# A change to a kernel

A Trainium2 kernel in Tile for eight cores. Each change is traced through the code before it is run; then its result is given, and at the end why.

## The inputs

From the reference program:

~~~python
D_MODEL = 1024
BATCH = 1
SEQ = 256
DEPTH = 1
D_A = D_MODEL // 2
GMLP_GROUPS = 4
GMLP_CHUNK = 128
D_B = D_MODEL // 2
CONV_WIDTH = 31
HEAD_DIM = 64
N_HEADS = D_MODEL // 128
D_C = N_HEADS * HEAD_DIM
MOBA_BLOCK = 256
MOBA_TOPK = 3
Q_CHUNK = 128
N_BRANCH = 3
D_BRANCH = 512
W_IN_COLS = 3 * D_A + 3 * D_B + 4 * D_C + N_BRANCH * D_MODEL
ALPHA = (2 * DEPTH) ** 0.25
BETA = (8 * DEPTH) ** -0.25
LN_EPS = 1e-5
kernel_name = "hybrid_gmlp_conformer_moba_deepnorm"
_first_inputs = setup_float32
_narrow_inputs = setup_float32
~~~

The reference program's inputs, by name, type and shape, before any split over the cores:

~~~text
x: bfloat16 [1, 256, 1024]
w_in: bfloat16 [1, 1024, 8192]
sg_w: bfloat16 [1, 4, 128, 128]
sg_b: bfloat16 [1, 4, 128]
v_ln_g: bfloat16 [1, 512]
v_ln_b: bfloat16 [1, 512]
conv_w: bfloat16 [1, 31, 512]
conv_b: bfloat16 [1, 512]
cv_ln_g: bfloat16 [1, 512]
cv_ln_b: bfloat16 [1, 512]
w_branch: bfloat16 [1, 3, 512, 1024]
w_out: bfloat16 [1, 1024, 1024]
ln_g: bfloat16 [1, 1024]
ln_b: bfloat16 [1, 1024]
~~~

## The kernel

This version passes the check below.

~~~python
import numpy as np
from concourse import mybir, bass
DT = mybir.dt.bfloat16
F32 = mybir.dt.float32
ALU = mybir.AluOpType
ACTF = mybir.ActivationFunctionType
A2 = 2.0 * 2.0 ** 0.25
A_HI = 2.375
A_LO = A2 - A_HI
ALL = ("core_a", "core_b", "hbm")
def input_shard_spec():
    return {
        "sg_w": (None, ("core_a", "core_b"), None, None),
        "sg_b": (None, ("core_a", "core_b"), None),
        "v_ln_g": (None, ALL),
        "v_ln_b": (None, ALL),
        "conv_w": (None, None, ALL),
        "conv_b": (None, ALL),
        "cv_ln_g": (None, ALL),
        "cv_ln_b": (None, ALL),
    }
def kernel(tc, ins, outs):
    with tc.manual_schedule():
        body(tc, ins, outs)
def body(tc, ins, outs):
    nc = tc.nc
    V, S, G, P = nc.vector, nc.scalar, nc.gpsimd, nc.tensor
    alpha = 2.0 ** 0.25
    x, out = ins["x"][0], outs[0][0]
    w_in, w_br, w_out = ins["w_in"][0], ins["w_branch"][0], ins["w_out"][0]
    slopes = 2.0 ** -np.arange(1, 9)
    krow_d = nc.inline_tensor((8.0 * slopes[:, None] * np.arange(256)[None, :]).astype(np.float32), name="alibi_rows")
    with tc.sbuf_pool(name="sb", bufs=1) as sb, tc.psum_pool(name="ps", bufs=1) as ps:
        def T(shape, name, dt=DT):
            return sb.tile(shape, dt, name=name)
        def PS(shape, name, dt=F32):
            return ps.tile(shape, dt, name=name, tag="sm", bufs=7)
        xs = T([128, 2, 1024], "xs")
        xT = T([128, 8, 256], "xT")
        w0 = T([128, 8, 512], "w0")
        wB = T([128, 8, 2, 64], "wB")
        wU = T([128, 8, 2, 64], "wU")
        wG = T([128, 8, 2, 64], "wG")
        wM = T([128, 8, 2, 64], "wM")
        wb = T([128, 3, 4, 2, 64], "wb")
        wo = T([128, 1024], "wo")
        xr = T([32, 1024], "xr")
        krow32 = T([1, 256], "krow32", F32)
        krow = T([1, 256], "krow")
        sgw = T([128, 128], "sgw")
        sgb = T([1, 128], "sgb")
        vb_row = T([1, 64], "vb_row")
        cb_row = T([1, 64], "cb_row")
        cvb_row = T([1, 64], "cvb_row")
        vg_bc = T([128, 64], "vg_bc")
        cvg_bc = T([128, 64], "cvg_bc")
        cwt = T([32, 64], "cwt")
        lng = T([128, 256], "lng")
        lnb = T([128, 256], "lnb")
        ident = T([128, 128], "ident")
        maskd = T([128, 128], "maskd")
        fold = T([128, 64], "fold")
        f16 = T([128, 2, 32], "f16")
        ones = T([1, 128], "ones")
        onesc = T([128, 1], "onesc")
        gm = T([128, 128], "gm", F32)
        nhalf = T([128, 2], "nhalf", F32)
        epst = T([128, 1], "epst", F32)
        Gt = T([128, 288], "Gt")
        warm = T([128, 512], "warm")
        junk = T([128, 1], "junk", F32)
        hsb = T([128, 4, 256], "hsb")
        rc = T([64, 8, 256], "rc")
        st_a, st_b = T([128, 12], "st_a", F32), T([128, 12], "st_b", F32)
        sr_a, sr_b = T([128, 8, 12], "sr_a", F32), T([128, 8, 12], "sr_b", F32)
        ybr = [T([64, 256], f"ybr{n}") for n in range(3)]
        ev = [T([128, 4, 256], f"ev{n}") for n in range(3)]
        mixed = T([128, 256], "mixed")
        prt = T([128, 4, 512], "prt")
        rp = T([128, 4, 512], "rp")
        fin = T([128, 256], "fin")
        fa = T([128, 8, 256], "fa")
        q_, k_, cv_, cg_ = [rc[:, i, :] for i in range(4)]
        wps = ps.tile([128, 512], F32, name="wps", tag="wps", bufs=1)
        def fill(n, w=256):
            for _ in range(n):
                P.matmul(out=wps[:, 0:w], lhsT=warm[:, 0:128], rhs=warm[:, 0:w], start=True, stop=True)
        xv = x.rearrange("(t p) d -> p t d", p=128)
        S.dma_start(out=xs[:, :, 0:512], in_=xv[:, :, 0:512])
        pid = nc.sync.partition_id()
        outs_sh = [rc[:], sr_a[:], sr_b[:], ev[0][:], ev[1][:], ev[2][:], rp[:], fa[:]]
        with tc.collective(replica_groups=[list(range(8))], shared_outs=outs_sh, sems=11) as cc:
            sem = list(cc.sems)
            def snd(i, dst, src, kw):
                inc = cc.remote_dma_broadcast_einops(dst, src, remote_sem=sem[i], **kw)
                return lambda: cc.wait_inc(sem[i], inc, acquire=[dst])
            AG = dict(repeat="R p f -> S p R f")
            E2 = dict(repeat="R (p j) t -> S (R p) j t", sizes={"p": 16})
            V.memset(warm[:], 0.0)
            V.memset(ident[:], 1.0)
            V.memset(cwt[:], 0.0)
            V.memset(junk[:], 0.0)
            V.memset(maskd[:], 0.0)
            G.affine_select(out=ident[:], in_=ident[:], compare_op=ALU.is_equal, fill=0.0, base=0,
                            pattern=[[-1, 128]], channel_multiplier=1)
            G.dma_start(out=cwt[0:31, :], in_=ins["conv_w"][0])
            G.dma_start(out=sgw[:], in_=ins["sg_w"][0, 0])
            S.activation(out=junk[:], in_=junk[:], func=ACTF.Tanh)
            wr = w_in.rearrange("(kc p) c -> p kc c", p=128)
            col0 = pid * 512 + 6 * 512
            for a, b in ((0, 2), (2, 4), (4, 8)):
                nc.sync.dma_start(out=w0[:, a:b, :], in_=wr[:, a:b, bass.ds(col0, 512)])
                if a == 0:
                    nc.sync.dma_start(out=xs[:, :, 512:1024], in_=xv[:, :, 512:1024])
            nc.sync.dma_start(out=krow32[:], in_=krow_d[bass.ds(pid, 1), :])
            def direct(dst, tys):
                for i, ty in enumerate(tys):
                    if ty is not None:
                        nc.sync.dma_start(out=dst[:, :, i, :], in_=wr[:, :, bass.ds(pid * 64 + 512 * ty, 64)])
            direct(wB, (3, 4))
            direct(wU, (1, 0))
            V.memset(ones[:], 1.0)
            V.memset(onesc[:], 1.0)
            V.memset(Gt[:], 0.0)
            V.memset(nhalf[:], -0.5)
            V.memset(epst[:], 4e-5)
            V.memset(f16[:], 0.0)
            for i in range(4):
                V.tensor_scalar(out=gm[32 * i:32 * i + 32, :].rearrange("p (a b) -> p a b", a=4),
                                in0=ident[32 * i:32 * i + 32, 32 * i:32 * i + 32].unsqueeze(1).to_broadcast([32, 4, 32]),
                                scalar1=1.0 / 1024.0, scalar2=None, op0=ALU.mult)
            f16a = T([128, 16], "f16a", F32)
            V.tensor_reduce(out=f16a[:], in_=ident[:].rearrange("p (r t) -> p t r", r=8),
                            axis=mybir.AxisListType.X, op=ALU.add)
            for a in range(2):
                V.tensor_copy(out=f16[:, a, a:32:2], in_=f16a[:])
            i2 = T([32, 2, 32], "i2")
            V.tensor_scalar(out=i2[:, 0, :], in0=ident[0:32, 0:32], scalar1=A_HI, scalar2=None, op0=ALU.mult)
            V.tensor_scalar(out=i2[:, 1, :], in0=ident[0:32, 0:32], scalar1=A_LO, scalar2=None, op0=ALU.mult)
            V.tensor_tensor(out=fold[:], in0=ident[:, 0:64], in1=ident[:, 64:128], op=ALU.add)
            G.affine_select(out=maskd[:], in_=maskd[:], compare_op=ALU.is_ge, fill=-1e30, base=0,
                            pattern=[[-1, 128]], channel_multiplier=1)
            for t_, nm in ((sgb, "sg_b"), (vb_row, "v_ln_b"), (cb_row, "conv_b"), (cvb_row, "cv_ln_b")):
                G.dma_start(out=t_[:], in_=(ins[nm][0] if nm == "sg_b" else ins[nm][:, :]))
            G.dma_start(out=cvg_bc[:], in_=ins["cv_ln_g"][:, :].to_broadcast([128, 64]))
            G.dma_start(out=vg_bc[:], in_=ins["v_ln_g"][:, :].to_broadcast([128, 64]))
            fill(11)
            def xtr(h):
                pt = PS([128, 2, 256], "xtp", DT)
                for kc in range(2):
                    for t in range(2):
                        P.transpose(out=pt[:, kc, 128 * t:128 * t + 128],
                                    in_=xs[:, t, 128 * (2 * h + kc):128 * (2 * h + kc) + 128], identity=ident[:])
                (V.tensor_copy if h % 2 == 0 else S.copy)(out=xT[:, 2 * h:2 * h + 2, :], in_=pt[:])
            xtr(0)
            xtr(1)
            Dm = T([128, 16, 64], "Dm")
            def conv_weights():
                wTc = T([128, 16], "wTc")
                cwp = PS([64, 32], "cwp", DT)
                P.transpose(out=cwp[:], in_=cwt[:], identity=ident[0:32, 0:32])
                cwv = cwp[:].rearrange("p (m two) -> p two m", two=2)
                for k in range(2):
                    V.tensor_scalar(out=wTc[64 * k:64 * k + 64, :], in0=cwv[:, k, :], scalar1=0.5, scalar2=None, op0=ALU.mult)
                G.affine_select(out=sgw[:], in_=sgw[:], compare_op=ALU.is_ge, fill=0.0, base=0,
                                pattern=[[-1, 128]], channel_multiplier=1)
                G.tensor_tensor(out=Dm[:], in0=fold[:].unsqueeze(1).to_broadcast([128, 16, 64]),
                                in1=wTc[:].unsqueeze(2).to_broadcast([128, 16, 64]), op=ALU.mult)
            acc = [PS([128, 2, 256], f"acc{i}") for i in range(2)]
            for kc in range(8):
                if kc == 2:
                    xtr(2)
                    xtr(3)
                for g in range(4):
                    P.matmul(out=acc[g // 2][:, g % 2, :], lhsT=w0[:, kc, g:512:4], rhs=xT[:, kc, :],
                             start=(kc == 0 and g % 2 == 0), stop=(kc == 7), skip_group_check=True)
                if kc == 3:
                    conv_weights()
                    V.tensor_copy(out=krow[:], in_=krow32[:])
                if kc == 5:
                    wmT = T([128, 128], "wmT")
                    wmp = PS([128, 128], "wmp", DT)
                    P.transpose(out=wmp[:], in_=sgw[:], identity=ident[:])
                    V.tensor_copy(out=wmT[:], in_=wmp[:])
            direct(wG, (2, None))
            V.tensor_copy(out=hsb[:, 0:2, :], in_=acc[0][:])
            V.tensor_copy(out=wG[0:1, 0, 1, 0:1], in_=hsb[0:1, 1, 255:256])
            S.copy(out=hsb[:, 2:4, :], in_=acc[1][:])
            w_rc = snd(0, rc[:], hsb[:], dict(rearrange="R (S i) g t -> S (i g) R t", sizes={"i": 16}))
            direct(wG, (None, 5))
            direct(wM, (14, 15))
            def dmm(w, name, o=None, ks=range(8)):
                o = o or PS([128, 256], name)
                for kc in ks:
                    P.matmul(out=o[:], lhsT=w[:, kc, :, :].rearrange("p a b -> p (a b)"), rhs=xT[:, kc, :],
                             start=(kc == 0), stop=(kc == 7))
                return o
            bp = dmm(wB, "bp")
            thb = T([64, 256], "thb")
            S.activation(out=thb[:], in_=bp[64:128, :], func=ACTF.Tanh, scale=0.5)
            V.scalar_tensor_tensor(out=Gt[0:64, 30:286], in0=thb[:], scalar=1.0, in1=bp[0:64, :], op0=ALU.add, op1=ALU.mult)
            V.tensor_copy(out=Gt[64:128, 29:285], in_=Gt[0:64, 30:286])
            rs = T([1, 128], "rs")
            rs_p = PS([1, 128], "rs_p")
            P.matmul(out=rs_p[:], lhsT=onesc[:], rhs=wmT[:], start=True, stop=True)
            V.tensor_copy(out=rs[:], in_=rs_p[:])
            lg = PS([128, 384], "lg")
            mk = dict(skip_group_check=True, stop=False)
            P.matmul(out=lg[:, 0:128], lhsT=ident[:], rhs=maskd[:], start=True, **mk)
            P.matmul(out=lg[:, 256:384], lhsT=ident[:], rhs=maskd[:], start=False, **mk)
            P.matmul(out=lg[:, 0:128], lhsT=ones[:], rhs=krow[:, 0:128], start=False, **mk)
            P.matmul(out=lg[:, 128:384], lhsT=ones[:], rhs=krow[:], start=False, **mk)
            up = dmm(wU, "up")
            vsb, usb = T([64, 256], "vsb"), T([64, 256], "usb")
            S.copy(out=vsb[:], in_=up[0:64, :])
            S.copy(out=usb[:], in_=up[64:128, :])
            cps = PS([128, 2, 64], "cps")
            for t in range(2):
                P.matmul(out=cps[:, t, :], lhsT=ones[:], rhs=cb_row[:], start=(t == 0), stop=False, skip_group_check=True)
            for t in range(2):
                for m in range(16):
                    o = 128 * t + 2 * m
                    P.matmul(out=cps[:, t, :], lhsT=Gt[:, o:o + 128], rhs=Dm[:, m, :],
                             start=False, stop=(m == 15), skip_group_check=True)
            vtp = PS([128, 2, 64], "vtp", DT)
            for t in range(2):
                P.transpose(out=vtp[:, t, :], in_=vsb[:, 128 * t:128 * t + 128], identity=ident[0:64, 0:64])
            V.tensor_copy(out=wb[0:1, 2, 0, 0, 0:1], in_=cps[0:1, 0, 0:1])
            for n in (2, 1, 0):
                wbn = w_br[n].rearrange("(q j) c -> q j c", j=4)
                for hh in range(2):
                    nc.sync.dma_start(out=wb[:, n, :, hh, :], in_=wbn[:, :, bass.ds(pid * 64 + 512 * hh, 64)])
            for hh in range(2):
                nc.sync.dma_start(out=wo[64 * hh:64 * hh + 64, :], in_=w_out[bass.ds(pid * 64 + 512 * hh, 64), :])
            nc.sync.dma_start(out=xr[:], in_=x[bass.ds(pid * 32, 32), :])
            for t_, nm in ((lng, "ln_g"), (lnb, "ln_b")):
                nc.sync.dma_start(out=t_[:],
                                  in_=ins[nm][0].rearrange("(j f) -> j f", j=4).unsqueeze(1).to_broadcast([4, 32, 256]))
            for t in range(2):
                V.bn_stats(out=st_b[:, 6 * t:6 * t + 6], in_=cps[:, t, :])
            w_sb = snd(1, sr_b[:], st_b[:], AG)
            vt = T([128, 2, 64], "vt")
            w_rc()
            P.matmul(out=lg[:, 128:384], lhsT=q_[:, 128:256], rhs=k_[:, 0:256], start=False, stop=True, skip_group_check=True)
            P.matmul(out=lg[:, 0:128], lhsT=q_[:, 0:128], rhs=k_[:, 0:128], start=False, stop=True, skip_group_check=True)
            thc, scg = T([64, 256], "thc"), T([64, 256], "scg")
            S.activation(out=thc[:], in_=cg_, func=ACTF.Tanh, scale=0.5)
            S.copy(out=vt[:], in_=vtp[:])
            cvp = PS([128, 2, 64], "cvp", DT)
            for t in range(2):
                P.transpose(out=cvp[:, t, :], in_=cv_[:, 128 * t:128 * t + 128], identity=ident[0:64, 0:64])
            nmax = [T([128, 1], f"nmax{t}", F32) for t in range(2)]
            nm2 = [T([128, 1], f"nm2{t}", F32) for t in range(2)]
            rsum = [T([128, 1], f"rsum{t}", F32) for t in range(2)]
            rec = [T([128, 1], f"rec{t}", F32) for t in range(2)]
            pe_ = [T([128, 128 + 128 * t], f"pe{t}") for t in range(2)]
            pn = [T([128, 128 + 128 * t], f"pn{t}") for t in range(2)]
            rng = [(0, 128), (128, 384)]
            def amax(t):
                V.tensor_reduce(out=nmax[t][:], in_=lg[:, rng[t][0]:rng[t][1]], axis=mybir.AxisListType.X,
                                op=ALU.max, negate=True)
                V.tensor_scalar(out=nm2[t][:], in0=nmax[t][:], scalar1=0.125, scalar2=None, op0=ALU.mult)
            amax(1)
            for t in range(2):
                V.bn_stats(out=st_a[:, 6 * t:6 * t + 6], in_=vt[:, t, :])
            w_sa = snd(2, sr_a[:], st_a[:], AG)
            amax(0)
            V.scalar_tensor_tensor(out=scg[:], in0=thc[:], scalar=1.0, in1=cg_, op0=ALU.add, op1=ALU.mult)
            cvt = T([128, 2, 64], "cvt")
            for t in (1, 0):
                S.activation(out=pe_[t][:], in_=lg[:, rng[t][0]:rng[t][1]], func=ACTF.Exp,
                             scale=0.125, bias=nm2[t][:], accum_out=rsum[t][:])
            S.copy(out=cvt[:], in_=cvp[:])
            def norm_stats(w, sr, nm):
                w()
                mv = T([128, 2, 2], nm + "mv", F32)
                for t in range(2):
                    V.bn_aggr(out=mv[:, t, :], in_=sr[:, :, 6 * t:6 * t + 6])
                rstd = T([128, 2], nm + "rs", F32)
                V.tensor_scalar(out=rstd[:], in0=mv[:, :, 1], scalar1=1e-5, scalar2=None, op0=ALU.add)
                G.tensor_tensor(out=rstd[:], in0=rstd[:], in1=nhalf[:], op=ALU.pow)
                return mv, rstd
            def softn(t):
                V.reciprocal(out=rec[t][:], in_=rsum[t][:])
                V.tensor_scalar(out=pn[t][:], in0=pe_[t][:], scalar1=rec[t][:], scalar2=None, op0=ALU.mult)
            mvb, rsb = norm_stats(w_sb, sr_b, "b")
            softn(1)
            softn(0)
            xgb = T([128, 2, 64], "xgb")
            for t in range(2):
                V.scalar_tensor_tensor(out=xgb[:, t, :], in0=cps[:, t, :], scalar=mvb[:, t, 0:1], in1=cvg_bc[:],
                                       op0=ALU.subtract, op1=ALU.mult)
            mva, rsa = norm_stats(w_sa, sr_a, "a")
            gp = dmm(wG, "gp")
            mp = dmm(wM, "mp", ks=range(4))
            zp = PS([64, 2, 128], "zp")
            for t in range(2):
                P.matmul(out=zp[:, t, :], lhsT=vb_row[:], rhs=rs[:], start=(t == 0), **mk)
                P.matmul(out=zp[:, t, :], lhsT=ones[:, 0:64], rhs=sgb[:], start=False, **mk)
            xnp = PS([128, 256], "xnp")
            for t in range(2):
                P.matmul(out=xnp[64:128, 128 * t:128 * t + 128], lhsT=cvb_row[:], rhs=ones[:], start=(t == 0), tile_position=(0, 64), **mk)
            ths = T([128, 256], "ths")
            sg = T([128, 256], "sg")
            S.activation(out=ths[:], in_=gp[:], func=ACTF.Tanh, scale=0.5)
            fill(2)
            ptp = PS([128, 3, 128], "ptp", DT)
            for b in (1, 2, 0):
                P.transpose(out=ptp[:, b, :], in_=(pn[0][:] if b == 0 else pn[1][:, 128 * b - 128:128 * b]), identity=ident[:])
            ptb = T([128, 3, 128], "ptb")
            S.copy(out=ptb[:], in_=ptp[:])
            fill(2)
            ot = PS([64, 256], "ot")
            P.matmul(out=ot[:], lhsT=cvt[:, 0, :], rhs=ptb[:, 0:2, :], start=True, stop=False, skip_group_check=True)
            P.matmul(out=ot[:, 128:256], lhsT=cvt[:, 1, :], rhs=ptb[:, 2, :], start=False, stop=True, skip_group_check=True)
            xn = T([128, 2, 64], "xn")
            for t in range(2):
                V.tensor_scalar(out=xn[:, t, :], in0=xgb[:, t, :], scalar1=rsb[:, t:t + 1], scalar2=None, op0=ALU.mult)
            for t in range(2):
                P.matmul(out=xnp[64:128, 128 * t:128 * t + 128], lhsT=xn[:, t, :], rhs=ident[:], start=False, stop=True,
                         skip_group_check=True, tile_position=(0, 64))
            dmm(wM, "mp", mp, range(4, 8))
            V.scalar_tensor_tensor(out=sg[:], in0=ths[:], scalar=1.0, in1=gp[:], op0=ALU.add, op1=ALU.mult)
            V.scalar_tensor_tensor(out=ybr[2][:], in0=ot[:], scalar=0.5, in1=scg[:], op0=ALU.mult, op1=ALU.mult)
            w_e2 = snd(3, ev[2][:], ybr[2][:], E2)
            ta = T([128, 256], "ta")
            pg = T([128, 256], "pg")
            S.activation(out=ta[64:128, :], in_=xnp[64:128, :], func=ACTF.Tanh, scale=0.5)
            V.scalar_tensor_tensor(out=pg[64:128, :], in0=xnp[64:128, :], scalar=0.25, in1=sg[64:128, :], op0=ALU.mult, op1=ALU.mult)
            V.scalar_tensor_tensor(out=ybr[1][:], in0=ta[64:128, :], scalar=1.0, in1=pg[64:128, :], op0=ALU.add, op1=ALU.mult)
            w_e1 = snd(4, ev[1][:], ybr[1][:], E2)
            vn0, vn = T([128, 2, 64], "vn0"), T([128, 2, 64], "vn")
            for t in range(2):
                V.tensor_scalar(out=vn0[:, t, :], in0=vt[:, t, :], scalar1=mva[:, t, 0:1], scalar2=rsa[:, t:t + 1],
                                op0=ALU.subtract, op1=ALU.mult)
            V.tensor_tensor(out=vn[:], in0=vn0[:], in1=vg_bc[:].unsqueeze(1).to_broadcast([128, 2, 64]), op=ALU.mult)
            for t in range(2):
                P.matmul(out=zp[:, t, :], lhsT=vn[:, t, :], rhs=wmT[:], start=False, stop=True, skip_group_check=True)
            sau = T([64, 256], "sau")
            V.tensor_tensor(out=sau[:], in0=sg[0:64, :], in1=usb[:], op=ALU.mult)
            V.scalar_tensor_tensor(out=ybr[0][:], in0=zp[:].rearrange("p a b -> p (a b)"), scalar=0.5, in1=sau[:],
                                   op0=ALU.mult, op1=ALU.mult)
            w_e0 = snd(5, ev[0][:], ybr[0][:], E2)
            gt = T([128, 3, 256], "gt")
            for hh in range(2):
                S.activation(out=gt[64 * hh:64 * hh + 64, 0:2, :], in_=rc[:, 4 + hh:8:2, :], func=ACTF.Tanh, scale=0.5)
            S.activation(out=gt[:, 2, :], in_=mp[:], func=ACTF.Tanh, scale=0.5)
            S.activation(out=junk[:], in_=epst[:], func=ACTF.Sqrt)
            fill(2)
            br = {n: PS([128, 256], f"br{n}") for n in (2, 1, 0)}
            mm = [T([128, 256], f"mm{n}", F32) for n in range(4)]
            for n, w in ((2, w_e2), (1, w_e1), (0, w_e0)):
                w()
                for j in range(4):
                    P.matmul(out=br[n][:], lhsT=wb[:, n, j, :, :].rearrange("p a b -> p (a b)"), rhs=ev[n][:, j, :],
                             start=(j == 0), stop=(j == 3))
                fill(3)
                V.scalar_tensor_tensor(out=mm[n][:], in0=gt[:, n, :], scalar=1.0, in1=br[n][:], op0=ALU.add, op1=ALU.mult)
                if n == 1:
                    V.tensor_tensor(out=mm[3][:], in0=mm[2][:], in1=mm[1][:], op=ALU.add)
            V.tensor_tensor(out=mixed[:], in0=mm[3][:], in1=mm[0][:], op=ALU.add)
            wr_ = []
            for i in range(4):
                tt, h = i // 2, i % 2
                for e in range(2):
                    pp = PS([128, 256], "pp")
                    c = 512 * h + 256 * e
                    P.matmul(out=pp[:], lhsT=mixed[:, tt:256:2], rhs=wo[:, c:c + 256], start=True, stop=True)
                    (V.tensor_copy if e == 0 else S.copy)(out=prt[:, i, 256 * e:256 * e + 256], in_=pp[:])
                wr_.append(snd(6 + i, rp[:, i, :], prt[:, i, :],
                               dict(rearrange="R (S t) c -> S (R t) c", sizes={"t": 16})))
            fill(6)
            po = [PS([128, 256], f"po{c}") for c in range(2)]
            for c in range(2):
                for e in range(2):
                    for j in range(4):
                        P.matmul(out=po[c][32 * j:32 * j + 32, :], lhsT=i2[:, e, :], rhs=xr[:, 256 * j:256 * j + 256],
                                 start=(e == 0), stop=False, tile_position=(0, 32 * j), skip_group_check=True)
            for i in range(4):
                tt, h = i // 2, i % 2
                wr_[i]()
                for c in range(2):
                    for jj in range(2):
                        j = 2 * h + jj
                        P.matmul(out=po[c][32 * j:32 * j + 32, :], lhsT=f16[:, tt, :], rhs=rp[:, i, 256 * jj:256 * jj + 256],
                                 start=False, stop=(tt == 1), tile_position=(0, 32 * j), skip_group_check=True)
            sq = T([128, 256], "sq", F32)
            st = T([128, 2], "st", F32)
            V.tensor_reduce(out=st[:, 0:1], in_=po[0][:], axis=mybir.AxisListType.X, op=ALU.add)
            S.activation(out=sq[:], in_=po[1][:], func=ACTF.Square, accum_out=st[:, 1:2])
            sp = PS([128, 2], "sp")
            P.matmul(out=sp[:], lhsT=gm[:], rhs=st[:], start=True, stop=True)
            m2 = T([128, 2], "m2", F32)
            V.tensor_scalar(out=m2[:, 0:1], in0=sp[:, 0:1], scalar1=sp[:, 0:1], scalar2=sp[:, 1:2],
                            op0=ALU.mult, op1=ALU.subtract)
            S.activation(out=m2[:, 1:2], in_=m2[:, 0:1], func=ACTF.Sqrt, scale=-1.0, bias=epst[:])
            f1 = T([128, 256], "f1", F32)
            V.scalar_tensor_tensor(out=f1[:], in0=po[0][:], scalar=sp[:, 0:1], in1=lng[:], op0=ALU.subtract, op1=ALU.mult)
            V.reciprocal(out=m2[:, 1:2], in_=m2[:, 1:2])
            V.scalar_tensor_tensor(out=fin[:], in0=f1[:], scalar=m2[:, 1:2], in1=lnb[:], op0=ALU.mult, op1=ALU.add)
            snd(10, fa[:], fin[:], AG)()
        ov = out.rearrange("(r t) (j f) -> j t r f", r=8, j=4)
        for j in range(4):
            (nc.sync if j % 2 == 0 else S).dma_start(out=ov[j], in_=fa[32 * j:32 * j + 32, :, :])
~~~

## The check

Each version is built for the chip and then run in the instruction-level simulator with its race detector on. The run must end, and the outputs must be finite and agree with the reference within bounds. A version can fail by a data race, a semaphore race, a deadlock, NaN or inf, wrong values, a read of memory that it has not written, or a refusal by the build. The simulator fills memory that was never written with NaN and refuses most reads of bytes that still belong to an earlier tile. Tile gives a tile its slot at its first write; tiles of one tag take their slots in the order in which the code first writes them, while other ready work may be reordered; a deadlock over slots is found when the kernel is built. The race detector takes semaphore waits and drains, with what follows from them, as order. Queue order serves between TensorE's matmuls and transposes, except in the row-tile case below; on another engine it does not order a compute instruction's write after an earlier compute instruction's read, whatever the distance. It also counts as data races, when nothing orders them, two engines on one PSUM bank and 32-partition quadrant, reads included; two matmuls from different row tiles of one tiling mode into one bank and quadrant; and two Pool instructions in which different Q7 cores both read or both write the same 16 partitions, the cores being counted from each operand's start partition. A wait on an engine's compute instruction covers its earlier compute instructions. Most reads of SBUF or PSUM bytes last written under another tensor's name are refused, padding included.

## Change 1, to the kernel above

~~~diff
--- before.py
+++ after.py
@@ -1,5 +1,6 @@
 import numpy as np
 from concourse import mybir, bass
+from concourse.libnrt import CoreAddress, get_dma_mask_from_physical, logical_to_physical_core_id
 DT = mybir.dt.bfloat16
 F32 = mybir.dt.float32
 ALU = mybir.AluOpType
@@ -398,7 +399,17 @@
             V.scalar_tensor_tensor(out=f1[:], in0=po[0][:], scalar=sp[:, 0:1], in1=lng[:], op0=ALU.subtract, op1=ALU.mult)
             V.reciprocal(out=m2[:, 1:2], in_=m2[:, 1:2])
             V.scalar_tensor_tensor(out=fin[:], in0=f1[:], scalar=m2[:, 1:2], in1=lnb[:], op0=ALU.mult, op1=ALU.add)
-            snd(10, fa[:], fin[:], AG)()
+            for arm in tc.SwitchCoreId([mybir.EngineType.Pool], n=128):
+                rank = arm.logical % 8
+                root = logical_to_physical_core_id(arm.logical - rank, arm.node_id_4)
+                peer = CoreAddress.from_physical(root)
+                mask = get_dma_mask_from_physical(arm.pa.phys, root)
+                cc.remote_dma(fa[:, rank, :], fin[:], remote_sem=sem[10], pid=peer.pnc, routing_id=peer.rid,
+                              dma_engine_mask=mask)
+                if rank == 0:
+                    total = sum(bin(get_dma_mask_from_physical(
+                        logical_to_physical_core_id(arm.logical + r, arm.node_id_4), root)).count("1") for r in range(8))
+                    cc.wait_inc(sem[10], total, acquire=[fa[:]])
         ov = out.rearrange("(r t) (j f) -> j t r f", r=8, j=4)
         for j in range(4):
             (nc.sync if j % 2 == 0 else S).dma_start(out=ov[j], in_=fa[32 * j:32 * j + 32, :, :])
~~~

### Trace

1. Hunks in order.
- Import hunk: adds `CoreAddress`, `get_dma_mask_from_physical` and `logical_to_physical_core_id`. No buffer is touched.
- Final exchange: `snd(10, fa[:], fin[:], AG)()` goes. In its place stands `for arm in tc.SwitchCoreId([mybir.EngineType.Pool], n=128)`, with one `cc.remote_dma` per arm into `fa[:, rank, :]` on `sem[10]`, and a `cc.wait_inc` only under `if rank == 0`. It touches `fin` [128, 256], `fa` [128, 8, 256] and semaphore index 10. No PSUM bank, pool tag or tile size changes.

2. What the removed line did. `snd` called `cc.remote_dma_broadcast_einops(dst, src, remote_sem=sem[i], **kw)` with `AG = dict(repeat="R p f -> S p R f")`. R is the sender and S the receiver. Each sender R put its `fin` into `fa[:, R, :]` on every receiver S from 0 to 7. The trailing `()` ran `cc.wait_inc(sem[10], inc, acquire=[fa[:]])` on every core. Two things went with it: seven of the eight destinations of each sender, and the wait on each core.

3. Arms run by hand.
- `arm.logical = 0`: rank is 0, root is the physical id of logical 0, and the core sends `fin` to slot `fa[:, 0, :]` on itself.
- `arm.logical = 3`: rank is 3, root is the physical id of logical 3 - 3 = 0, and slot 3 on core 0 is written.
- `arm.logical = 7`: rank is 7, root is again logical 0, and slot 7 on core 0 is written.
- `arm.logical = 127`: rank is 7, root is logical 120. With one group of eight this arm is for another placement of the group.

The slot index 0..7 fits dim 1 of `fa`. The shapes match: [128, 256] bf16 on both sides, 512 bytes per partition. After all arms, core 0 holds eight slots, 128 x 8 x 256 elements, the whole of `fa`.

4. Does the root's wait cover all eight arrivals? `total` sums the popcount of the masks for r = 0..7, using the same function, the same root and the same physical ids that each sender used for its own `dma_engine_mask`. If every engine in a mask adds one, the full count needs every sender's last part. The Trainium skill says that a DMA's intermediate semaphore value does not tell which bytes have landed, and only the full count does. Here the wait is for the sum of all eight, so an early engine of one sender cannot stand in for a late one of another. How `cc.remote_dma` counts per engine is not printed, so the equality with `total` stays unproved, though sender and receiver derive it from the same call.

5. Is `fin` complete before the Pool arm sends it? It is written by `V.scalar_tensor_tensor(out=fin[:], ...)` just above and named as the source of `cc.remote_dma`. Tile tracks that read after the write and supplies the wait. `fin` has no later writer, so no slot or reuse hazard follows.

6. Is `fa` held at one address on all cores? It appears in `outs_sh`, given to `tc.collective(... shared_outs=outs_sh, sems=11)`, and `sem[10]` is the eleventh of those semaphores. No other `snd` uses index 10: indices 0 to 5 are the earlier exchanges and 6 to 9 are the `wr_` ones. No count on it is mixed.

7. Who reads `fa`, and on which cores? After the collective block:
`for j in range(4):` `(nc.sync if j % 2 == 0 else S).dma_start(out=ov[j], in_=fa[32 * j:32 * j + 32, :, :])`.
This loop has no condition on `pid` or on rank, and the diff leaves it unchanged. Every core therefore issues four DMAs: j = 0 reads partitions 0-31, j = 1 reads 32-63, j = 2 reads 64-95, j = 3 reads 96-127, each with all eight slots. The source is 32 x 8 x 256 elements in each.

8. Which bytes of `fa` exist on core 3? Writers of `fa` in the whole kernel: the allocation `fa = T([128, 8, 256], "fa")` writes nothing, there is no memset of it, and the only data writer is the new `cc.remote_dma`. Its `pid=peer.pnc, routing_id=peer.rid` come from `CoreAddress.from_physical(root)`, so core 3's own arm writes core 0's memory. No arm of any rank addresses core 3. The same holds for cores 1, 2, 4, 5, 6 and 7: their `fa` gets zero of its 8 slots, even the core's own one.

9. Could an earlier tile have filled those bytes? The pool is `bufs=1` and each `T` call gives its own name, so `fa` shares no slot by tag. Bytes last written under another name would be refused in any case. Could the missing wait on those cores matter? There is nothing to wait for, since no data is coming; their output DMAs go ahead as soon as the switch permits, or before. The reads of step 7 on seven cores meet memory never written, filled with NaN, and copy it towards `out`.

10. Could the harness ignore outputs other than core 0's? The printed lines do not show how `outs[0][0]` is collected. Even then the reads on cores 1 to 7 take place in the run, and an unwritten read like these is a failure by itself.

11. Remaining places. On core 0 the readers on `nc.sync` and `S` come after the switch, and `acquire=[fa[:]]` is the line that ties them to the arrivals. Pool does no compute on `fa`, so the two-core Q7 rule is not engaged. Whether the builder accepts an arm with a wait next to arms without one is not shown.

12. Weighing. The unwritten `fa` on seven of eight cores does not depend on any schedule: no line writes it, and four unconditional DMAs read it. Possible faults, the per-engine increment count and the builder's view of the switch, rest on unseen lines and rank below. The forecast is a read of never-written memory at the final stores on the non-root cores, with NaN in their output as its other face.

Verdict before the run: it reads memory that it has not written, or goes out of bounds (chance of passing: 14 in 100).

### Result

The version read memory that it had not written, or went out of bounds.

~~~text
concourse.bass_interp.WorkerFailure: Worker process crashed during simulation: 2 (exit code 1), 3 (exit code 1), 4 (exit code 1), 5 (exit code 1), 7 (exit code 1), 8 (exit code 1)
Worker 2 raised RuntimeError: Attempt to read data for sbuf tensor fa_152 (id: 56) accessed memory that's uninitialized
(The other workers' errors are in this exception's `raised`, and on stderr.)
~~~

## Trying a fix

Step 8 found it: worker 2's refused read of uninitialized `fa_152` is a non-root core's unconditional store from `fa`; the numbering likely starts at 1 for core 0. The stores belong in the `rank == 0` arm, where the eight slots arrive, so the root-only gather stays.

~~~diff
--- before.py
+++ after.py
@@ -400,4 +400,5 @@
             V.reciprocal(out=m2[:, 1:2], in_=m2[:, 1:2])
             V.scalar_tensor_tensor(out=fin[:], in0=f1[:], scalar=m2[:, 1:2], in1=lnb[:], op0=ALU.mult, op1=ALU.add)
+            ov = out.rearrange("(r t) (j f) -> j t r f", r=8, j=4)
             for arm in tc.SwitchCoreId([mybir.EngineType.Pool], n=128):
                 rank = arm.logical % 8
@@ -411,5 +412,4 @@
                         logical_to_physical_core_id(arm.logical + r, arm.node_id_4), root)).count("1") for r in range(8))
                     cc.wait_inc(sem[10], total, acquire=[fa[:]])
-        ov = out.rearrange("(r t) (j f) -> j t r f", r=8, j=4)
-        for j in range(4):
-            (nc.sync if j % 2 == 0 else S).dma_start(out=ov[j], in_=fa[32 * j:32 * j + 32, :, :])
+                    for j in range(4):
+                        G.dma_start(out=ov[j], in_=fa[32 * j:32 * j + 32, :, :])
~~~

Only the root arm now reads `fa`, after its declared count, and Pool issues the four stores because the switch holds only Pool. No other core reads the unwritten slots. The open risks are the equality of `total` with the real increments, the builder's view of output DMAs in an arm, and a check that may compare `out` on every core, where seven now stay unwritten. The last weighs most. Chance of passing: 50 in 100.

The patched version passed the check.

The run confirms the root-only stores in the simulator; the patched version was not run on a chip. The patch cures the fault: seven cores no longer read `fa`, and the gather stays. It gives up the stores on those cores, whose `out` this kernel leaves unwritten, and the split of the four stores over `nc.sync` and `S`. How `out` is collected is not printed; the pass suggests that those seven are not judged.

## Why change 1 failed

The rule comes from the check: a version can fail by a read of memory that it has not written, and a DMA's read of never-written bytes of `fa` is refused. Before the change the all-gather protected these stores. It pushed each core's `fin` into all eight cores' `fa`, and each core declared the count, so the four reads of `fa` waited for eight filled slots wherever they ran.

Waiting alone could not have saved them afterwards: a count held over the join says when a read may start, and writes no bytes.

The trace in hindsight. The forecast was right, and steps 7 and 8 decided it. Step 9 is false where it says "there is nothing to wait for" and that the stores go ahead "as soon as the switch permits, or before": after the join they wait for the largest announced total, which the join pads on the other cores. Step 2 is false for the same reason where it counts "the wait on each core" as gone: `cc.wait_inc` only declares a count, and the stores after the join still wait on every core. Steps 9 and 12 have NaN travel on to the output; the simulator refused the read instead, so nothing was copied from those bytes.

Step 4's count was left unproved. The patched version ended with correct outputs, and announced counts are waited for at the end, so `total` was reached, though this does not show how each engine adds. Step 10's collection of `out` is still not printed; the patched version passed with seven cores storing nothing, so those outputs are likely not judged. Step 11's doubt whether the builder accepts a wait in one arm only is settled: the simulation started. Step 3's remark on logical 127 is a guess.

To carry over. When an all-to-all exchange is turned into a gather to one root, check every later read of the destination that still runs on a core which no longer receives all the bytes it reads.
